# Attention stage: scheduling of the value-output split, the first score and transpose steps, and the weight-split lead

A Trainium2 kernel in Tile, reviewed for correctness before it was run.

## The reference

~~~python
import jax, jax.numpy as jnp
from jax import lax
import numpy as np
D_MODEL = 1024
BATCH = 1
SEQ = 256
DEPTH = 2
N_MIXERS = 2
N_HEADS = 16
HEAD_DIM = D_MODEL // N_HEADS
MOBA_BLOCK = 256
MOBA_TOPK = 3
Q_CHUNK = 32
ROPE_THETA = 10000.0
CONV_WIDTH = 3
D_FF = 2816
RMS_EPS = 1e-6
NEG_INF = -1e30
N_CONV_LAYERS = (DEPTH + 1) // 2
N_ATTN_LAYERS = DEPTH // 2
kernel_name = "hybrid_shortconv_moba_convffn"
def rmsnorm(x, g):
    xf = x.astype(jnp.float32)
    var = jnp.mean(xf * xf, axis=-1, keepdims=True)
    return (xf * lax.rsqrt(var + RMS_EPS)).astype(x.dtype) * g
def causal_dwconv(x, w):
    S = x.shape[1]
    xp = jnp.pad(x, ((0, 0), (CONV_WIDTH - 1, 0), (0, 0)))
    y = xp[:, 0:S] * w[0]
    for j in range(1, CONV_WIDTH):
        y = y + xp[:, j:j + S] * w[j]
    return y
def short_conv_mixer(h, w_in, w_conv, w_out):
    bcv = h @ w_in
    b, c, v = jnp.split(bcv, 3, axis=-1)
    return (b * causal_dwconv(c * v, w_conv)) @ w_out
def rope(x, pos):
    half = HEAD_DIM // 2
    inv = ROPE_THETA ** (-jnp.arange(half, dtype=jnp.float32) / half)
    ang = pos.astype(jnp.float32)[:, None] * inv[None, :]
    cos = jnp.cos(ang).astype(x.dtype)
    sin = jnp.sin(ang).astype(x.dtype)
    x1, x2 = x[..., :half], x[..., half:]
    return jnp.concatenate([x1 * cos - x2 * sin, x2 * cos + x1 * sin], axis=-1)
def moba_attention(h, w_qkv, w_o):
    Bsz, S, _ = h.shape
    qkv = (h @ w_qkv).reshape(Bsz, S, 3, N_HEADS, HEAD_DIM)
    q = jnp.transpose(qkv[:, :, 0], (0, 2, 1, 3))
    k = jnp.transpose(qkv[:, :, 1], (0, 2, 1, 3))
    v = jnp.transpose(qkv[:, :, 2], (0, 2, 1, 3))
    pos = jnp.arange(S, dtype=jnp.int32)
    q = rope(q, pos) * (HEAD_DIM ** -0.5)
    k = rope(k, pos)
    n_blocks = -(-S // MOBA_BLOCK)
    pad = n_blocks * MOBA_BLOCK - S
    k = jnp.pad(k, ((0, 0), (0, 0), (0, pad), (0, 0)))
    v = jnp.pad(v, ((0, 0), (0, 0), (0, pad), (0, 0)))
    k_blocks = k.reshape(Bsz, N_HEADS, n_blocks, MOBA_BLOCK, HEAD_DIM)
    v_blocks = v.reshape(Bsz, N_HEADS, n_blocks, MOBA_BLOCK, HEAD_DIM)
    k_mean = jnp.mean(k_blocks.astype(jnp.float32), axis=3).astype(k.dtype)
    topk = min(MOBA_TOPK, n_blocks)
    b_idx = jnp.arange(Bsz)[:, None, None, None]
    h_idx = jnp.arange(N_HEADS)[None, :, None, None]
    block_ids = jnp.arange(n_blocks)
    key_off = jnp.arange(MOBA_BLOCK)
    q_off = jnp.arange(Q_CHUNK)
    def chunk(c):
        q0 = c * Q_CHUNK
        qc = lax.dynamic_slice_in_dim(q, q0, Q_CHUNK, axis=2)
        qpos = q0 + q_off
        own = q0 // MOBA_BLOCK
        gate = jnp.einsum('bhqd,bhnd->bhqn', qc, k_mean).astype(jnp.float32)
        gate = jnp.where((block_ids < own)[None, None, None, :], gate, NEG_INF)
        _, top_i = lax.top_k(gate, topk)
        rank_valid = jnp.arange(topk) < jnp.minimum(own, MOBA_TOPK)
        kg = k_blocks[b_idx, h_idx, top_i]
        vg = v_blocks[b_idx, h_idx, top_i]
        s_sel = jnp.einsum('bhqd,bhqnjd->bhqnj', qc, kg).astype(jnp.float32)
        s_sel = jnp.where(rank_valid[:, None], s_sel, NEG_INF)
        s_sel = s_sel.reshape(Bsz, N_HEADS, Q_CHUNK, topk * MOBA_BLOCK)
        ko = lax.dynamic_slice_in_dim(k, own * MOBA_BLOCK, MOBA_BLOCK, axis=2)
        vo = lax.dynamic_slice_in_dim(v, own * MOBA_BLOCK, MOBA_BLOCK, axis=2)
        s_own = jnp.einsum('bhqd,bhjd->bhqj', qc, ko).astype(jnp.float32)
        kpos = own * MOBA_BLOCK + key_off
        s_own = jnp.where(kpos[None, :] <= qpos[:, None], s_own, NEG_INF)
        p = jax.nn.softmax(jnp.concatenate([s_sel, s_own], axis=-1), axis=-1).astype(v.dtype)
        p_sel = p[..., :topk * MOBA_BLOCK].reshape(Bsz, N_HEADS, Q_CHUNK, topk, MOBA_BLOCK)
        p_own = p[..., topk * MOBA_BLOCK:]
        return (jnp.einsum('bhqnj,bhqnjd->bhqd', p_sel, vg)
                + jnp.einsum('bhqj,bhjd->bhqd', p_own, vo))
    o = lax.map(chunk, jnp.arange(S // Q_CHUNK))
    o = jnp.transpose(o, (1, 0, 3, 2, 4)).reshape(Bsz, S, N_HEADS * HEAD_DIM)
    return o @ w_o
def conv_ffn(h, w_up, w_conv, w_down):
    gu = causal_dwconv(h @ w_up, w_conv)
    g, u = jnp.split(gu, 2, axis=-1)
    return (jax.nn.silu(g) * u) @ w_down
def setup_inputs(seed: int = 0) -> dict:
    key = jax.random.key(seed)
    ks = jax.random.split(key, 16)
    D = D_MODEL
    f32 = jnp.float32
    def nrm(k, shape, scale):
        return jax.random.normal(k, shape, dtype=f32) * scale
    return {
        "x": nrm(ks[0], (BATCH, SEQ, D), 1.0),
        "mix_norm": 1.0 + nrm(ks[1], (DEPTH, D), 0.02),
        "sc_w_in": nrm(ks[2], (N_CONV_LAYERS, D, 3 * D), D ** -0.5),
        "sc_w_conv": nrm(ks[3], (N_CONV_LAYERS, CONV_WIDTH, D), CONV_WIDTH ** -0.5),
        "sc_w_out": nrm(ks[4], (N_CONV_LAYERS, D, D), D ** -0.5),
        "moba_w_qkv": nrm(ks[5], (N_ATTN_LAYERS, D, 3 * D), D ** -0.5),
        "moba_w_o": nrm(ks[6], (N_ATTN_LAYERS, D, D), D ** -0.5),
        "ffn_norm": 1.0 + nrm(ks[7], (DEPTH, D), 0.02),
        "ffn_w_up": nrm(ks[8], (DEPTH, D, 2 * D_FF), D ** -0.5),
        "ffn_w_conv": nrm(ks[9], (DEPTH, CONV_WIDTH, 2 * D_FF), CONV_WIDTH ** -0.5),
        "ffn_w_down": nrm(ks[10], (DEPTH, D_FF, D), D_FF ** -0.5),
        "final_norm": 1.0 + nrm(ks[11], (D,), 0.02),
    }
def reference(x, mix_norm, sc_w_in, sc_w_conv, sc_w_out, moba_w_qkv, moba_w_o,
              ffn_norm, ffn_w_up, ffn_w_conv, ffn_w_down, final_norm):
    for i in range(DEPTH):
        h = rmsnorm(x, mix_norm[i])
        j = i // N_MIXERS
        if i % N_MIXERS == 0:
            x = x + short_conv_mixer(h, sc_w_in[j], sc_w_conv[j], sc_w_out[j])
        else:
            x = x + moba_attention(h, moba_w_qkv[j], moba_w_o[j])
        x = x + conv_ffn(rmsnorm(x, ffn_norm[i]), ffn_w_up[i], ffn_w_conv[i], ffn_w_down[i])
    return rmsnorm(x, final_norm)
_drawn_inputs = setup_inputs
def setup_inputs(seed=0):
    import zlib
    import numpy as np
    out = dict(_drawn_inputs(seed))
    spreads = {}
    factors = {'ffn_norm': 3.469, 'final_norm': 2.827}
    for name, (base, spread) in spreads.items():
        noise = np.random.default_rng([zlib.crc32(name.encode()), seed]).standard_normal(out[name].shape)
        drawn = base * np.exp(spread * noise) if base else spread * noise
        out[name] = __import__('jax').numpy.asarray(drawn.astype(out[name].dtype))
    for name, factor in factors.items():
        out[name] = (out[name] * factor).astype(out[name].dtype)
    return out
~~~

## The kernel before

This version passed the check below.

~~~python
from contextlib import ExitStack
import numpy as np
import concourse.bass as bass
import concourse.tile as tile
from concourse import mybir
from concourse._compat import with_exitstack
F32 = mybir.dt.float32
F32R = mybir.dt.float32r
AF = mybir.ActivationFunctionType
ALU = mybir.AluOpType
P = 128
D = 1024
T = 256
DFF = 2816
NH = 16
HD = 64
ND = D // P
NF = DFF // P
EPS = 1e-6
NEG = -1e30
U = 1024
U0 = 3 * P
LAG_MIX = 3
LAG_FFN = 4
NG = 4
GROUPS = 4
LOADS = 4
SPLITS = 6
NBIG = 14
NT = 10
NPS = 7
WARM = 8
FIRST = [(0,), (1,), (2, 3), (4, 5), (6, 7)]
def weight_plan():
    plan = [("first", n) for n in range(len(FIRST))]
    for j in range(ND):
        if j:
            plan += [("in", 0, 1, j), ("in", 0, 2, j), ("in", 0, 0, j)]
        if j >= LAG_MIX:
            plan.append(("out", 0, j - LAG_MIX))
    plan += [("out", 0, j) for j in range(ND - LAG_MIX, ND)]
    for layer in range(2):
        if layer == 1:
            for g in range(GROUPS):
                plan += [(n, g, half) for n in "qk" for half in range(2)]
                if g in (0, GROUPS - 1):
                    plan += [("v", g // 2, c) for c in range(4)]
            plan += [("o", m) for m in range(ND)]
        for j in range(NF):
            plan += [("up", layer, 0, j), ("up", layer, 1, j)]
            if j >= LAG_FFN:
                plan.append(("down", layer, j - LAG_FFN))
        plan += [("down", layer, j) for j in range(NF - LAG_FFN, NF)]
    return plan
PLAN = weight_plan()
INDEX = {k: i for i, k in enumerate(PLAN)}
NU = len(PLAN)
WIDTH = [U0 * len(FIRST[k[1]]) if k[0] == "first" else U for k in PLAN]
CHUNKS = [[0, 1], [2], [3], [4], [5]]
while CHUNKS[-1][-1] + 1 < NU:
    _s = CHUNKS[-1][-1] + 1
    CHUNKS.append(list(range(_s, min(_s + 2, NU))))
CHUNK_OF = {u: (c, sum(WIDTH[v] for v in us if v < u)) for c, us in enumerate(CHUNKS) for u in us}
CHUNK_WIDTH = [sum(WIDTH[u] for u in us) for us in CHUNKS]
CHUNK_START = [P * sum(CHUNK_WIDTH[:c]) for c in range(len(CHUNKS))]
class InOrder:
    def __init__(self, tc, engine):
        self.tc, self.engine, self.last = tc, engine, None
    def __getattr__(self, name):
        f = getattr(self.engine, name)
        def call(*args, **kw):
            r = f(*args, **kw)
            if self.last is not None:
                self.tc.add_manual_dep(
                    r.ins,
                    self.last.name,
                    mybir.DependencyInfo(
                        mybir.DependencyClass.NoSync, mybir.DependencyReason.DATA
                    ),
                    reason="issue order",
                )
            self.last = r.ins
            return r
        return call
@with_exitstack
def trunk(ctx: ExitStack, tc: tile.TileContext, x, wall, small, ropes, masks, final, out):
    nc = tc.nc
    V, S, G, E, Q = (
        InOrder(tc, e) for e in (nc.vector, nc.scalar, nc.gpsimd, nc.tensor, nc.sync)
    )
    cp = ctx.enter_context(tc.tile_pool(name="cp", bufs=1))
    wp = ctx.enter_context(tc.tile_pool(name="wp", bufs=LOADS))
    ap_ = ctx.enter_context(tc.tile_pool(name="act", bufs=2))
    pp = ctx.enter_context(tc.tile_pool(name="pp", bufs=4, space=bass.MemoryType.PSUM))
    head = cp.tile([P, NG * ND + 2 * T], F32, name="head")
    gn_c = head[:, : NG * ND]
    xt = [head[:, NG * ND :].rearrange("p (a t) -> p a t", a=2)]
    xt += [cp.tile([P, 2, T], F32, name=f"xt{i}") for i in range(1, 4)]
    sm = cp.tile([P, 3 * ND + 2 * 3 * 2 * NF], F32, name="sm")
    rope = cp.tile([P, 3, T], F32, name="rope")
    mk = cp.tile([P, P + T], F32, name="mk")
    ones = cp.tile([P, P], F32, name="ones")
    def gain(i, m):
        return gn_c[:, i * ND + m : i * ND + m + 1]
    def mix_tap(t, j):
        o = t * ND + j
        return sm[:, o : o + 1]
    def ffn_tap(layer, t, half, j):
        o = 3 * ND + ((layer * 3 + t) * 2 + half) * NF + j
        return sm[:, o : o + 1]
    state = {"dma": 0, "split": 0}
    raw, hi, lo = {}, {}, {}
    def load_chunk():
        c = state["dma"]
        state["dma"] += 1
        w = CHUNK_WIDTH[c]
        raw[c] = wp.tile([P, w], F32, name=f"raw{c}", tag="raw", bufs=LOADS)
        s = CHUNK_START[c]
        src = wall[s : s + P * w].rearrange("(p f) -> p f", p=P)
        cuts = [0, U0, w] if c == 0 else [0, w]
        for a, b in zip(cuts, cuts[1:]):
            Q.dma_start(raw[c][:, a:b], src[:, a:b])
    def load_x(queue, a, b):
        o = NG * ND + 2 * T
        if b <= o:
            queue.dma_start(head[:, a:b], x[:, a:b])
        else:
            dst = xt[1 + (a - o) // (2 * T)]
            queue.dma_start(dst, x[:, a:b].rearrange("p (a t) -> p a t", a=2))
    def split_next():
        u = state["split"]
        if u >= NU:
            return
        state["split"] += 1
        c, o = CHUNK_OF[u]
        while state["dma"] <= min(c + LOADS - 1, len(CHUNKS) - 1):
            load_chunk()
        w = WIDTH[u]
        src = raw[c][:, o : o + w]
        hi[u] = wp.tile([P, w], F32R, name=f"hi{u}", tag="hi", bufs=SPLITS)
        lo[u] = wp.tile([P, w], F32R, name=f"lo{u}", tag="lo", bufs=SPLITS)
        if u == 0:
            V.tensor_copy(hi[u], src)
        else:
            S.activation(hi[u], src, AF.Copy)
        V.tensor_sub(lo[u], src, hi[u].bitcast(F32))
    def unit(key):
        u = INDEX[key]
        while state["split"] <= u:
            split_next()
        return hi[u], lo[u]
    tasks = []
    def spawn(*gens):
        tasks.extend(gens)
    def slot(splits=1):
        for _ in range(splits):
            split_next()
        for g in sorted(tasks, key=lambda g: g.__name__ == "rotate"):
            if next(g, StopIteration) is StopIteration:
                tasks.remove(g)
    def bank(name, tag="b"):
        return pp.tile([P, 2, T], F32, name=name, tag=tag, bufs=4)
    class Norm:
        def __init__(self):
            self.xh, self.xl, self.sq, self.total = [None] * ND, [None] * ND, [], None
    def xslice(m):
        return xt[m // 2][:, m % 2, :]
    def square(i, pair, nm):
        nm.sq.append(pair_tile(f"sq{i}_{pair}"))
        S.activation(nm.sq[-1], xt[pair], AF.Square)
    def sum_squares(i, nm):
        a, b, c, d = nm.sq
        V.tensor_add(a, a, b)
        V.tensor_add(c, c, d)
        yield
        V.tensor_add(a, a, c)
        nm.total = half_tile(f"total{i}")
        V.tensor_add(nm.total, a[:, 0, :], a[:, 1, :])
    def scaled(i, ms, nm):
        for m in ms:
            xh = ap_.tile([P, T], F32R, name=f"xh{i}_{m}", tag=f"xh{m}", bufs=1)
            xl = ap_.tile([P, T], F32R, name=f"xl{i}_{m}", tag=f"xl{m}", bufs=1)
            S.activation(xh, xslice(m), AF.Copy, scale=gain(i, m))
            V.scalar_tensor_tensor(
                xl, xslice(m), gain(i, m), xh.bitcast(F32), op0=ALU.mult, op1=ALU.subtract
            )
            nm.xh[m], nm.xl[m] = xh, xl
    def prep(i, pair, nm, splits=2):
        scaled(i, (2 * pair, 2 * pair + 1), nm)
        if pair:
            square(i, pair - 1, nm)
        if pair == 3:
            square(i, pair, nm)
            for _ in range(splits):
                split_next()
            for _ in sum_squares(i, nm):
                pass
    def table(func):
        t = ap_.tile([P, 1], F32, name="table", tag="table", bufs=1)
        S.activation(t, ones[:, 0:1], func)
    def finish_norm(i, nm, squared=False, cols=False, tag="b"):
        ps = bank(f"ss{i}", tag=tag)
        total = nm.total
        E.matmul(ps[:, 0, :], ones, total, start=True, stop=True)
        if cols:
            for t in range(2):
                E.matmul(
                    ps[:, 1, t : t + 1],
                    total[:, t * P : (t + 1) * P],
                    ones[:, 0:1],
                    start=False,
                    stop=True,
                    skip_group_check=True,
                )
        n = T + 2 if cols else T
        rms = ap_.tile([P, T + 2], F32, name=f"rms{i}", tag="rms", bufs=1)
        ss = ps.rearrange("p a t -> p (a t)")[:, :n]
        S.activation(rms[:, :n], ss, AF.Sqrt, bias=eps, scale=1.0 / D)
        nm.r = ap_.tile([P, T + 2], F32, name=f"rstd{i}", tag="rstd", bufs=2)
        V.reciprocal(nm.r[:, :n], rms[:, :n])
        if squared:
            nm.r2 = ap_.tile([P, T], F32, name=f"rstd2{i}", tag="rstd2", bufs=1)
            V.tensor_mul(nm.r2, nm.r[:, :T], nm.r[:, :T])
    def passes(dst, w, a, start, stop):
        wh, wl = w
        ah, al = a
        kw = {"skip_group_check": True}
        E.matmul(dst, wh, ah, start=start, stop=False, **kw)
        E.matmul(dst, wh, al, start=False, stop=False, **kw)
        E.matmul(dst, wl, ah, start=False, stop=stop, **kw)
    def project(dst, w, nm, ks=range(ND), start=True):
        wh, wl = w
        for k in ks:
            s = slice(k * P, (k + 1) * P)
            passes(
                dst, (wh[:, s], wl[:, s]), (nm.xh[k], nm.xl[k]), start=start and k == 0, stop=k == ND - 1
            )
    class Accum:
        def __init__(self, name):
            self.b = [bank(f"{name}{i}", tag="a") for i in range(4)]
        def add(self, key, a, first, last, ms=range(ND)):
            wh, wl = unit(key)
            for m in ms:
                s = slice(m * P, (m + 1) * P)
                passes(
                    self.b[m // 2][:, m % 2, :],
                    (wh[:, s], wl[:, s]),
                    a,
                    start=first and m % 2 == 0,
                    stop=last,
                )
        def finish(self, keys, parts, then):
            for pair in range(4):
                for m in (2 * pair, 2 * pair + 1):
                    for n, (key, a) in enumerate(zip(keys, parts)):
                        self.add(key, a, False, n == len(keys) - 1, [m])
                V.tensor_add(xt[pair], xt[pair], self.b[pair])
                if pair:
                    then(pair - 1)
            then(3)
    class TokenAccum:
        def __init__(self, name):
            self.b = [
                [bank(f"{name}{t}{h}", tag="a").rearrange("p a t -> p (a t)") for h in range(2)]
                for t in range(2)
            ]
        def seed(self):
            for t in range(2):
                for m in range(ND):
                    E.matmul(
                        self.b[t][m // 4][:, m % 4 * P : (m % 4 + 1) * P],
                        xslice(m)[:, t * P : (t + 1) * P],
                        ident,
                        is_transpose=True,
                        start=m % 4 == 0,
                        stop=False,
                        skip_group_check=True,
                    )
        def add(self, key, a, first, last, ts=range(2), hs=range(2)):
            if first:
                self.seed()
            wh, wl = unit(key)
            kw = {"skip_group_check": True}
            for t in ts:
                ah, al = (v[:, t * P : (t + 1) * P] for v in a)
                for h in hs:
                    s = slice(h * 512, (h + 1) * 512)
                    dst = self.b[t][h]
                    E.matmul(dst, ah, wh[:, s], start=False, stop=False, **kw)
                    E.matmul(dst, al, wh[:, s], start=False, stop=False, **kw)
                    E.matmul(dst, ah, wl[:, s], start=False, stop=last, **kw)
        def finish(self, keys, parts, then):
            for t in range(2):
                for h in range(2):
                    for n, (key, a) in enumerate(zip(keys, parts)):
                        self.add(key, a, False, n == len(keys) - 1, [t], [h])
                self.norm(t)
        def norm(self, t):
            ss, rms, r = (
                ap_.tile([P, 3], F32, name=f"{n}4_{t}", tag=f"{n}4", bufs=2)
                for n in ("ss", "rms", "r")
            )
            for h in range(2):
                sq = pair_tile(f"sq4_{t}{h}").rearrange("p a t -> p (a t)")
                S.activation(sq, self.b[t][h], AF.Square, accum_out=ss[:, h : h + 1])
            V.tensor_scalar(ss[:, 2:3], ss[:, 0:1], 1.0 / D, EPS, op0=ALU.mult, op1=ALU.add)
            S.activation(rms[:, 0:1], ss[:, 1:2], AF.Sqrt, bias=ss[:, 2:3], scale=1.0 / D)
            V.reciprocal(r[:, 0:1], rms[:, 0:1])
            for h in range(2):
                s = slice(h * 512, (h + 1) * 512)
                o = pair_tile(f"of{t}{h}").rearrange("p a t -> p (a t)")
                V.scalar_tensor_tensor(
                    o, self.b[t][h], r[:, 0:1], gain_row[:, s], op0=ALU.mult, op1=ALU.mult
                )
                (Q if h else S).dma_start(out[t * P : (t + 1) * P, s], o)
    def split_act(h, l, v):
        S.activation(h, v, AF.Copy)
        V.tensor_sub(l, v, h.bitcast(F32))
    def half_tile(name):
        return ap_.tile([P, T], F32, name=name, tag="t", bufs=NT)
    def pair_tile(name):
        return ap_.tile([P, 2, T], F32, name=name, tag="big", bufs=NBIG)
    def split_tiles(name):
        return tuple(
            ap_.tile([P, T], F32R, name=name + c, tag="ps" + c, bufs=NPS) for c in "hl"
        )
    def taps(y, src, w):
        S.activation(y, src, AF.Copy, scale=w(2))
        V.scalar_tensor_tensor(y[:, 1:], src[:, : T - 1], w(1), y[:, 1:], op0=ALU.mult, op1=ALU.add)
        V.scalar_tensor_tensor(y[:, 2:], src[:, : T - 2], w(0), y[:, 2:], op0=ALU.mult, op1=ALU.add)
    V.memset(ones, 1.0)
    eps = cp.tile([P, 1], F32, name="eps")
    V.memset(eps, EPS)
    o = NG * ND
    load_chunk()
    load_x(S, 0, o + T)
    load_x(S, o + T, o + 2 * T)
    load_chunk()
    load_x(S, o + 2 * T, o + 4 * T)
    load_chunk()
    load_x(Q, o + 4 * T, o + 6 * T)
    load_chunk()
    load_x(Q, o + 6 * T, o + 8 * T)
    Q.dma_start(sm, small)
    ident = mk[:, 0:P]
    causal1 = mk[:, P : P + T]
    causal0 = causal1[:, P:T]
    table(AF.Sqrt)
    busy = bank("busy", tag="a")
    for _ in range(WARM):
        E.matmul(busy[:, 0, :P], ones, ones, start=True, stop=True)
    nm = Norm()
    ys = {}
    def mix_cv(j, cv_ps, out_y):
        cn, cv, y = (half_tile(f"{n}{j}") for n in ("cn", "cv", "y"))
        V.tensor_mul(cn, cv_ps[:, 0, :], nm0.r2)
        V.tensor_mul(cv, cv_ps[:, 1, :], cn)
        yield
        taps(y, cv, lambda t: mix_tap(t, j))
        G.tensor_mul(y, y, nm0.r[:, :T])
        out_y.append(y)
    def mix_b(j, b_ps, in_y, wait=1):
        for _ in range(wait):
            yield
        yb = half_tile(f"yb{j}")
        V.tensor_mul(yb, b_ps[:, 0, :], in_y[0])
        yield
        ys[j] = split_tiles(f"ys{j}")
        split_act(*ys[j], yb)
    nm0 = nm
    cv_ps, b_ps = bank("cv0", tag="a"), bank("b0", tag="a")
    dsts = (cv_ps[:, 0, :], cv_ps[:, 1, :], b_ps[:, 0, :])
    for n, ks in enumerate(FIRST):
        wh, wl = unit(("first", n))
        scaled(0, ks, nm)
        for part, (w, x_) in enumerate(((wh, nm.xh), (wl, nm.xh), (wh, nm.xl))):
            for k in ks:
                for i, dst in enumerate(dsts):
                    c = i * len(ks) + k - ks[0]
                    E.matmul(
                        dst,
                        w[:, c * P : (c + 1) * P],
                        x_[k],
                        start=k == 0 and part == 0 and i != 1,
                        stop=k == 7 and part == 2,
                        skip_group_check=True,
                    )
    square(0, 0, nm)
    square(0, 1, nm)
    split_next()
    split_next()
    square(0, 2, nm)
    square(0, 3, nm)
    split_next()
    sums = sum_squares(0, nm)
    box0, cv0_ps, b0_ps = [], cv_ps, b_ps
    for j in range(1, ND):
        cv_ps, b_ps, box = bank(f"cv{j}"), bank(f"b{j}"), []
        project(cv_ps[:, 0, :], unit(("in", 0, 1, j)), nm)
        if j == 1:
            next(sums)
        slot(1 + (j == 3))
        project(cv_ps[:, 1, :], unit(("in", 0, 2, j)), nm, start=False)
        if j == 1:
            next(sums, None)
        else:
            spawn(mix_cv(j, cv_ps, box))
        slot()
        project(b_ps[:, 0, :], unit(("in", 0, 0, j)), nm)
        if j == 1:
            finish_norm(0, nm, squared=True, tag="a")
            spawn(mix_cv(0, cv0_ps, box0), mix_b(0, b0_ps, box0, 2), mix_cv(1, cv_ps, box))
        spawn(mix_b(j, b_ps, box, 1 + (j == 1)))
        slot()
        if j >= LAG_MIX:
            if j == LAG_MIX:
                acc = Accum("mo")
            acc.add(("out", 0, j - LAG_MIX), ys[j - LAG_MIX], j == LAG_MIX, False)
            slot()
    for j in range(ND - LAG_MIX, ND - 2):
        acc.add(("out", 0, j), ys[j], False, False)
        slot()
    while tasks:
        slot(0)
    nm = Norm()
    acc.finish(
        [("out", 0, j) for j in (ND - 2, ND - 1)],
        [ys[j] for j in (ND - 2, ND - 1)],
        lambda pair: prep(1, pair, nm),
    )
    def ffn(layer, nm, i, then):
        acc, ps = (TokenAccum if then is None else Accum)(f"fo{layer}"), {}
        gus = {}
        def whole(j):
            gn, y = pair_tile(f"gn{layer}_{j}"), pair_tile(f"gy{layer}_{j}")
            s, p = half_tile(f"s{layer}_{j}"), half_tile(f"p{layer}_{j}")
            V.tensor_mul(gn, gus[j], nm.r[:, None, :T].to_broadcast([P, 2, T]))
            yield
            for h in range(2):
                taps(y[:, h, :], gn[:, h, :], lambda t: ffn_tap(layer, t, h, j))
            yield
            S.activation(s, y[:, 0, :], AF.Silu)
            V.tensor_mul(p, s, y[:, 1, :])
            yield
            ps[j] = split_tiles(f"ps{layer}_{j}")
            split_act(*ps[j], p)
        for j in range(NF):
            if layer == 0 and j == 2:
                Q.dma_start(rope, ropes)
                Q.dma_start(mk, masks)
            gu = gus[j] = bank(f"gu{layer}_{j}")
            wg, wu = unit(("up", layer, 0, j)), unit(("up", layer, 1, j))
            if j == 0:
                for ks in ((0, 1), (2, 3), (4, 5), (6, 7)):
                    project(gu[:, 0, :], wg, nm, ks)
                    project(gu[:, 1, :], wu, nm, ks, start=False)
                slot()
                slot()
            else:
                project(gu[:, 0, :], wg, nm)
                slot()
                project(gu[:, 1, :], wu, nm, start=False)
                if j == 1:
                    finish_norm(i, nm)
                    table(AF.Silu)
                    spawn(whole(0))
                spawn(whole(j))
                slot()
            if j >= LAG_FFN:
                acc.add(("down", layer, j - LAG_FFN), ps[j - LAG_FFN], j == LAG_FFN, False)
                slot()
        for j in range(NF - LAG_FFN, NF - 2):
            acc.add(("down", layer, j), ps[j], False, False)
            slot()
        while tasks:
            slot(0)
        table(AF.Sqrt)
        acc.finish(
            [("down", layer, j) for j in (NF - 2, NF - 1)],
            [ps[j] for j in (NF - 2, NF - 1)],
            then,
        )
    nm2 = Norm()
    ffn(0, nm, 1, lambda pair: prep(2, pair, nm2))
    nm = nm2
    vt = [cp.tile([P, NH, HD], F32, name=f"vt{t}") for t in range(2)]
    qkr, probs, pts, os_, held = {}, {}, {}, {}, []
    def rotate(n, g, i, ps):
        a, b = pair_tile(f"{n}a{g}"), pair_tile(f"{n}b{g}")
        V.tensor_mul(a, ps[0][:, i : i + 1, :].to_broadcast([P, 2, T]), rope[:, 1:3, :])
        yield
        V.tensor_mul(b, ps[1][:, i : i + 1, :].to_broadcast([P, 2, T]), rope[:, 0:2, :])
        V.tensor_add(a, a, b)
        qkr[n, g] = a
    def group(g):
        ps = [bank(f"qk{g}_0"), None]
        for i, n in enumerate("qk"):
            if g == 0 and i == 0:
                ps[1] = bank(f"qk{g}_1")
                units = [unit((n, g, half)) for half in range(2)]
                for ks in ((0, 1), (2, 3), (4, 5), (6, 7)):
                    for half in range(2):
                        project(ps[half][:, 0, :], units[half], nm, ks)
            for half in range(2):
                if ps[half] is None:
                    ps[half] = bank(f"qk{g}_{half}")
                if g or i:
                    project(ps[half][:, i, :], unit((n, g, half)), nm, start=i == 0)
                if half == 0:
                    (held.append if g == 0 else spawn)(rotate(n, g, i, ps))
                slot()
                yield
    def v_stage(half):
        vps = [bank(f"v{half}_{t}").rearrange("p a t -> p (a t)") for t in range(2)]
        for c in range(4):
            wh, wl = unit(("v", half, c))
            for k2 in range(2):
                k = 2 * c + k2
                s = slice(k2 * 512, (k2 + 1) * 512)
                for t in range(2):
                    ts_ = slice(t * P, (t + 1) * P)
                    kw = {"skip_group_check": True}
                    E.matmul(vps[t], nm.xh[k][:, ts_], wh[:, s], start=k == 0, stop=False, **kw)
                    E.matmul(vps[t], nm.xl[k][:, ts_], wh[:, s], start=False, stop=False, **kw)
                    E.matmul(vps[t], nm.xh[k][:, ts_], wl[:, s], start=False, stop=k == 7, **kw)
            if c == 3:
                spawn(evac_v(half, vps))
            slot()
            yield
    def evac_v(half, vps):
        for t in range(2):
            S.activation(
                vt[t][:, half * 8 : half * 8 + 8, :],
                vps[t].rearrange("p (h d) -> p h d", d=HD),
                AF.Copy,
                scale=nm.r[:, T + t : T + t + 1],
            )
        yield
    SPANS = ((0, T, 1), (T, T + P, 0))
    def scores(g):
        q, k = qkr.pop(("q", g)), qkr.pop(("k", g))
        ps = [bank(f"s{g}_{h}", tag="a").rearrange("p a t -> p (a t)") for h in range(4)]
        for half in range(2):
            for c0, c1, t in SPANS:
                for h in range(4):
                    rows = slice(32 * h, 32 * h + 32)
                    E.matmul(
                        ps[h][:, c0:c1],
                        q[rows, half, t * P : (t + 1) * P],
                        k[rows, half, : c1 - c0],
                        start=half == 0 and t == 1,
                        stop=half == 1,
                        skip_group_check=True,
                    )
        spawn(softmax(g, ps))
    def softmax(g, ps):
        sm = [pair_tile(f"sm{g}_{h}").rearrange("p a t -> p (a t)") for h in range(4)]
        mx, nmx, sums, inv = (
            ap_.tile([P, 8], F32, name=f"{n}{g}", tag=n) for n in ("mx", "nmx", "sums", "inv")
        )
        parts = [(2 * h + t, h, slice(c0, c1)) for h in range(4) for c0, c1, t in SPANS]
        for c, h, cols in parts:
            V.tensor_tensor_reduce(
                sm[h][:, cols], ps[h][:, cols], causal1 if c % 2 else causal0,
                op0=ALU.add, op1=ALU.max, scale=1.0, scalar=NEG, accum_out=mx[:, c : c + 1],
            )
            if c % 4 == 2:
                two = slice(2 * h - 2, 2 * h + 2)
                V.tensor_scalar(nmx[:, two], mx[:, two], -(HD**-0.5), None, op0=ALU.mult)
        yield
        for c, h, cols in parts:
            v = sm[h][:, cols]
            S.activation(
                v, v, AF.Exp, bias=nmx[:, c : c + 1], scale=HD**-0.5, accum_out=sums[:, c : c + 1]
            )
        yield
        V.reciprocal(inv, sums)
        for c, h, cols in parts:
            v = sm[h][:, cols]
            V.tensor_scalar(v, v, inv[:, c : c + 1], None, op0=ALU.mult)
        probs[g] = sm
    def transpose(g):
        sm = probs.pop(g)
        pts[g] = []
        for h in range(4):
            pt = bank(f"pt{g}_{h}", tag="a").rearrange("p a t -> p (a t)")
            E.transpose(pt[:, 0:P], sm[h][:, T : T + P], ident)
            E.transpose(pt[:, P:T], sm[h][:, 0:P], ident)
            E.transpose(pt[:, T : T + P], sm[h][:, P:T], ident)
            sb = pair_tile(f"ptsb{g}_{h}").rearrange("p a t -> p (a t)")[:, : T + P]
            S.activation(sb, pt[:, : T + P], AF.Copy)
            pts[g].append(sb)
    def values(g):
        pt = pts.pop(g)
        o = bank(f"o{g}")
        for e in range(2):
            for t in range(2):
                for h in (2 * e, 2 * e + 1):
                    E.matmul(
                        o[h % 2 * HD : (h % 2 + 1) * HD, e, t * P : T],
                        vt[t][:, 4 * g + h, :],
                        pt[h][:, T * t : T * t + (T if t == 0 else P)],
                        start=e == 0 and t == 0,
                        stop=t == 1,
                        skip_group_check=True,
                    )
        hl = [ap_.tile([P, 2, T], F32R, name=f"o{c}{g}", tag=f"o{c}{g}", bufs=1) for c in "hl"]
        split_act(*hl, o)
        for e in range(2):
            os_[2 * g + e] = tuple(v[:, e, :] for v in hl)
    def stage(*gens):
        for g in gens:
            yield from g
    split_next()
    steps = stage(group(0), v_stage(0))
    for n, _ in enumerate(steps):
        if n == 2:
            finish_norm(2, nm, cols=True)
            V.tensor_mul(rope, rope, nm.r[:, None, :T].to_broadcast([P, 3, T]))
            spawn(*held)
            table(AF.Exp)
        if n == 6:
            scores(0)
    for g in range(1, GROUPS):
        last = g == GROUPS - 1
        steps = stage(group(g), *([v_stage(1)] if last else []))
        for n, _ in enumerate(steps):
            if n == 2 and g == 1:
                transpose(0)
            if n == 0 and g > 1:
                scores(g - 1)
                values(g - 2)
            if n == 3 and g > 1:
                transpose(g - 1)
            if n == 4:
                scores(g)
    transpose(GROUPS - 1)
    values(GROUPS - 2)
    def part(m, ps, ks):
        wh, wl = unit(("o", m))
        for k in ks:
            s = slice(k * P, (k + 1) * P)
            passes(
                ps[:, m % 2, :],
                (wh[:, s], wl[:, s]),
                os_[k],
                start=m % 2 == 0 and k == 0,
                stop=k == ND - 1,
            )
    nm = Norm()
    for pair in range(4):
        ps = bank(f"ao{pair}")
        if pair == 0:
            part(0, ps, range(4))
            values(GROUPS - 1)
            part(0, ps, (4, 5))
            part(1, ps, range(6))
            slot()
            part(0, ps, (6, 7))
            part(1, ps, (6, 7))
            table(AF.Sqrt)
            slot()
        else:
            for m in (2 * pair, 2 * pair + 1):
                part(m, ps, range(ND))
                slot()
        V.tensor_add(xt[pair], xt[pair], ps)
        prep(3, pair, nm, splits=0)
    gain_row = cp.tile([P, D], F32, name="gain_row")
    Q.dma_start(gain_row, final.to_broadcast([P, D]))
    ffn(1, nm, 3, None)
def shape_constants():
    half = HD // 2
    inv = np.float32(10000.0) ** (-np.arange(half, dtype=np.float32) / np.float32(half))
    ang = np.arange(T, dtype=np.float32)[:, None] * inv.astype(np.float32)[None, :]
    cos, sin = np.cos(ang).T, np.sin(ang).T
    c4, s4 = np.concatenate([cos] * 4, 0), np.concatenate([sin] * 4, 0)
    ropes = np.stack([-s4, c4, s4], 1).astype(np.float32)
    masks = np.zeros((P, P + T), np.float32)
    masks[:, :P] = np.eye(P)
    row, col = np.arange(P)[:, None], np.arange(P)[None, :]
    masks[:, 2 * P : 3 * P] = np.where(col <= row, 0.0, NEG)
    return ropes, masks
def kernel(**inputs):
    import concourse.bacc as bacc
    from concourse.bass_utils import run_bass_kernel_spmd
    a = {k: np.asarray(v) for k, v in inputs.items()}
    def columns(w, c):
        return w[:, c].reshape(ND, P, len(c)).transpose(1, 0, 2)
    def head_columns(base, g, half):
        h = base + 4 * g * HD + np.arange(4 * HD).reshape(4, 2, HD // 2)
        return h[:, half].reshape(-1)
    def weight(key):
        kind = key[0]
        if kind == "first":
            w = a["sc_w_in"][0].reshape(ND, P, 3, ND, P)[list(FIRST[key[1]]), :, :, 0, :]
            return w[:, :, [1, 2, 0]].transpose(1, 2, 0, 3)
        if kind == "in":
            return columns(a["sc_w_in"][0], key[2] * D + key[3] * P + np.arange(P))
        if kind == "out":
            return a["sc_w_out"][0][key[2] * P : (key[2] + 1) * P]
        if kind == "up":
            return columns(a["ffn_w_up"][key[1]], key[2] * DFF + key[3] * P + np.arange(P))
        if kind == "down":
            return a["ffn_w_down"][key[1]][key[2] * P : (key[2] + 1) * P]
        if kind == "v":
            w = a["moba_w_qkv"][0][:, 2 * D + key[1] * 512 : 2 * D + (key[1] + 1) * 512]
            return w.reshape(ND, P, 512)[2 * key[2] : 2 * key[2] + 2].transpose(1, 0, 2)
        if kind in "qk":
            return columns(a["moba_w_qkv"][0], head_columns(D * "qk".index(kind), *key[1:]))
        return columns(a["moba_w_o"][0], key[1] * P + np.arange(P))
    units = [np.ascontiguousarray(weight(k)).reshape(P, -1) for k in PLAN]
    wall = np.concatenate(
        [np.concatenate([units[u] for u in us], 1).reshape(-1) for us in CHUNKS]
    )
    gains = np.stack([a["mix_norm"][0], a["ffn_norm"][0], a["mix_norm"][1], a["ffn_norm"][1]])
    small = np.concatenate(
        [a["sc_w_conv"][0].reshape(3 * ND, P), a["ffn_w_conv"].reshape(2 * 3 * 2 * NF, P)]
    ).T
    ropes, masks = shape_constants()
    x = a["x"][0].T.reshape(ND, P, T).transpose(1, 0, 2).reshape(P, ND * T)
    arrays = {
        "x": np.concatenate([gains.reshape(NG * ND, P).T, x], 1),
        "wall": wall,
        "small": small,
        "ropes": ropes,
        "masks": masks,
        "final": a["final_norm"].reshape(1, D),
    }
    arrays = {k: np.ascontiguousarray(v) for k, v in arrays.items()}
    nc = bacc.Bacc("TRN2", target_bir_lowering=False, num_devices=1)
    args = [
        nc.dram_tensor(n, v.shape, mybir.dt.from_np(v.dtype), kind="ExternalInput").ap()
        for n, v in arrays.items()
    ]
    args.append(nc.dram_tensor("out", (T, D), F32, kind="ExternalOutput").ap())
    with tile.TileContext(nc) as tc:
        trunk(tc, *args)
    r = run_bass_kernel_spmd(nc, [arrays], core_ids=[0])
    got = np.asarray(r.results[0]["out"])
    return np.ascontiguousarray(got.reshape(1, T, D))
~~~

## The change

The change smooths the attention phase of the second layer. The hi/lo split of each group's attention output becomes a queued task, so that it is issued inside the next slot and does not sit at the head of the Scalar and Vector queues straight after the value matmuls. The first group's scores move one step later, behind the V projection, and its transposes move with them so that every transpose in the loop is at step 3. The extra weight split before the attention stage is dropped.

~~~diff
--- before.py
+++ after.py
@@ -604,34 +604,34 @@
                         stop=t == 1,
                         skip_group_check=True,
                     )
         hl = [ap_.tile([P, 2, T], F32R, name=f"o{c}{g}", tag=f"o{c}{g}", bufs=1) for c in "hl"]
-        split_act(*hl, o)
         for e in range(2):
             os_[2 * g + e] = tuple(v[:, e, :] for v in hl)
+        def split_values():
+            split_act(*hl, o)
+            yield
+        spawn(split_values())
     def stage(*gens):
         for g in gens:
             yield from g
-    split_next()
     steps = stage(group(0), v_stage(0))
     for n, _ in enumerate(steps):
         if n == 2:
             finish_norm(2, nm, cols=True)
             V.tensor_mul(rope, rope, nm.r[:, None, :T].to_broadcast([P, 3, T]))
             spawn(*held)
             table(AF.Exp)
-        if n == 6:
+        if n == 7:
             scores(0)
     for g in range(1, GROUPS):
         last = g == GROUPS - 1
         steps = stage(group(g), *([v_stage(1)] if last else []))
         for n, _ in enumerate(steps):
-            if n == 2 and g == 1:
-                transpose(0)
             if n == 0 and g > 1:
                 scores(g - 1)
                 values(g - 2)
-            if n == 3 and g > 1:
+            if n == 3:
                 transpose(g - 1)
             if n == 4:
                 scores(g)
     transpose(GROUPS - 1)
~~~

## The check

The check is the build for the chip, then a run in the instruction-level simulator with its race detector on. The run must end, and the outputs must be finite and agree with the reference within bounds. The ways it can end:

A. it passes
B. a data race: two accesses to the same memory (SBUF, PSUM or DRAM) that nothing orders, a PSUM bank conflict among them
C. a semaphore race: a wait that different increments can meet, or an increment or clear that is not ordered with a wait and can change what the wait sees
D. deadlock or hang: instructions wait on each other for ever, whether the build finds the cycle, the simulator stops, or the run times out
E. NaN or inf turns up in an output or on the way
F. wrong values: finite, but they differ from the reference by more than the check allows
G. a read of memory that was never written or still holds another tile's data, or an access out of bounds
H. the build refuses the kernel: no space, an operand or instruction that the hardware rules do not allow, or a check of the builder such as low-precision accumulation
I. the chip stops the program with an error

## The review, before the run

**Step counts.** `group(g)` yields four times and `v_stage` four times. `stage(group(0), v_stage(0))` therefore gives n = 0..7, and `if n == 7: scores(0)` is reached. The held rotates are spawned at n = 2 and run at the slots of n = 3 and n = 4, so `qkr` is filled by then.

**softmax(0) before transpose(0).** The softmax now starts in group 1. Its three phases run at the slots of n = 0, 1 and 2, and `probs[0]` is set at the last. `transpose(0)` at n = 3 finds it. For g = 2 and 3, scores at n = 0 put the phases at n = 1, 2 and 3, and the transpose follows the n = 3 slot. `scores(3)` at n = 4 leaves the slots of n = 5, 6 and 7. All safe.

**PSUM tag "a", four banks.** The banks of `scores(0)` are freed by the first softmax phase at n = 0 of group 1, before `transpose(0)` takes four at n = 3. Later groups alternate in the same way. Safe.

**PSUM tag "b", four banks.** The order is qk2_0, o0, qk2_1, qk3_0, o1, qk3_1, v1_0, v1_1, o2, ao0, o3. The delayed split holds o0 and o1 for one more slot. At v1_1, qk3_0, o1 and qk3_1 already have their last readers earlier in program order. At o3 only o2, ao0 and o3 are live. No slot cycle.

**Tag "big", 14 slots.** The peak is about 12: four ptsb of group 2, four sm and four ptsb of group 3. Safe.

**Weight splits.** Dropping `split_next()` only shortens the lead, and `unit()` still splits on demand. Reuse of six hi/lo slots and four raw slots gets no tighter.

**The delayed split: the least trusted place.** `values(g)` now publishes `os_[2 * g + e]` at once, but the only writes of the `hl` tiles sit in `split_values`, which runs only when some later `slot()` is called. Each group needs a slot between `values(g)` and its first reader in `part`.

- Groups 0 and 1: `values` runs at n = 0 of groups 2 and 3, and the slot of n = 1 emits the split. Safe.
- Group 3: `values(GROUPS - 1)` is followed by `slot()` before `part(0, ps, (6, 7))`. Safe.
- Group 2: `values(GROUPS - 2)` comes after the loop. What follows is `part(0, ps, range(4))`, `values(GROUPS - 1)`, `part(0, ps, (4, 5))`, `part(1, ps, range(6))`, and only then `slot()`. `unit()` inside `part` calls `split_next`, which never runs `tasks`; `transpose` and `values` call no slot either.

So `os_[4]` and `os_[5]` are read before anything writes them. `part(0, ps, (4, 5))` issues six matmuls on them, and k = 4, 5 of `part(1, ps, range(6))` issue six more. The tags `oh2` and `ol2` have `bufs=1` and belong to this group alone, so no earlier data is there.

Tile derives dependencies from program order. With no earlier writer, these matmuls get no read-after-write edge. The later `S.activation` and `V.tensor_sub` are instead ordered after them as write-after-read. That order means there is no data race, and the wrong order is fixed deterministically. The tile does not even have a slot by write at that point. Either the tool refuses the read, or the simulator reads never-written SBUF, which is NaN, into the accumulation of ao0.

The old code called `split_act(*hl, o)` inside `values`, so the write always preceded the read.

**Alternatives.** If nothing flags the read itself, the NaN travels through `xt[0]` to the output. A builder that cannot place a tile whose first access is a read could report a refusal or a deadlock. Every route starts from the same unwritten read.

Chances: A 3%, B 2%, C 1%, D 9%, E 10%, F 3%, G 64%, H 7%, I 1%.
Forecast: G.

## The result

The version read memory that it had not written, or went out of bounds.

~~~text
RuntimeError: Attempt to read data for sbuf tensor oh2_4701 (id: 664) accessed memory that's uninitialized
~~~

## The repair

A later version passed the same check. Against the failing version:

~~~diff
--- before.py
+++ after.py
@@ -590,7 +590,7 @@
             sb = pair_tile(f"ptsb{g}_{h}").rearrange("p a t -> p (a t)")[:, : T + P]
             S.activation(sb, pt[:, : T + P], AF.Copy)
             pts[g].append(sb)
-    def values(g):
+    def values(g, now=False):
         pt = pts.pop(g)
         o = bank(f"o{g}")
         for e in range(2):
@@ -611,6 +611,8 @@
             split_act(*hl, o)
             yield
         spawn(split_values())
+        if now:
+            next(tasks[-1])
     def stage(*gens):
         for g in gens:
             yield from g
@@ -635,7 +637,7 @@
             if n == 4:
                 scores(g)
     transpose(GROUPS - 1)
-    values(GROUPS - 2)
+    values(GROUPS - 2, True)
     def part(m, ps, ks):
         wh, wl = unit(("o", m))
         for k in ks:
@@ -652,7 +654,7 @@
         ps = bank(f"ao{pair}")
         if pair == 0:
             part(0, ps, range(4))
-            values(GROUPS - 1)
+            values(GROUPS - 1, True)
             part(0, ps, (4, 5))
             part(1, ps, range(6))
             slot()
~~~

## Which parts matter

Each of these was run through the same check:

- only the part of the repair at lines 593 to 593 (from `def values(g):`) of the failing version: read memory that it had not written, or went out of bounds, as before
- the repair without its part at lines 614 to 614 (from `def stage(*gens):`) of the failing version: read memory that it had not written, or went out of bounds, as before
- the repair without its part at lines 638 to 638 (from `values(GROUPS - 2)`) of the failing version: read memory that it had not written, or went out of bounds, as before
- the repair without its part at lines 655 to 655 (from `values(GROUPS - 1)`) of the failing version: passed the check

## Why

The fault lies in splitting publication from production in `values(g)`. The failing version still sets `os_[2 * g + e]` at once, but moves `split_act(*hl, o)`, the only write of the `hl` tiles, into the generator `split_values`. It then only queues that generator with `spawn(split_values())`. `spawn` appends to `tasks`, and nothing runs a queued task except a call of `slot()`.

For groups 0 and 1 the delay is harmless. `values` runs after step n = 0 of the next but one group, and the slot of step n = 1 emits the split long before `part` exists.

For group 2 it is not. In code order after the last loop come:

1. `transpose(GROUPS - 1)`, with no slot;
2. `values(GROUPS - 2)`, which queues the split of group 2;
3. `part(0, ps, range(4))`, which reads only groups 0 and 1;
4. `values(GROUPS - 1)`, which queues the split of group 3;
5. `part(0, ps, (4, 5))`, which reads `os_[4]` and `os_[5]`, the two halves of group 2's tiles;
6. `part(1, ps, range(6))`, which reads them again;
7. `slot()`, the first place where group 2's split can be emitted.

`unit` inside `part` may call `split_next`, but that splits weights and never walks `tasks`. Steps 5 and 6 therefore issue 12 matmuls on group 2's tiles, two output columns by two k values by three passes, before either tile has a write.

The name in the message fits. The tiles are named `f"o{c}{g}"`, so c = "h" and g = 2 give `oh2`. The first matmul in `passes` uses `ah`, the high part, so the high tile is the first one read. Its tag `oh2` has `bufs=1` and no other user, so no earlier write of that tile exists. The checker reports memory that is "uninitialized".

The repair adds a parameter `now` and, after the spawn, `if now:` with `next(tasks[-1])`. `spawn` has just appended the split, so `tasks[-1]` is that generator, and `next` runs it up to its `yield`. The split is thereby issued inside `values`. The generator stays in the list, and the next `slot()` only finishes and removes it, so nothing is written twice. `values(GROUPS - 2, True)` uses this for group 2. This cures the order itself: the write now precedes every read in the code.

The runs separate the parts. The signature alone fails as before. Without the `if now:` lines the flag does nothing, and the failure is the same. Without the change at `values(GROUPS - 2)` it is also the same. Without the change at `values(GROUPS - 1)` the version passes, because the `slot()` of step 7 already stands before `part(0, ps, (6, 7))`. That fourth part is not needed for this check; it only issues group 3's split earlier.

The other edits have nothing to do with the fault. The move of `scores(0)` to n = 7, the transposes at n = 3 and the dropped `split_next()` all remain in the version that passed.

The evidence does not settle what the matmuls would have produced, nor which of the eight of the 12 that read `oh2` raised the message; the code makes the first one of step 5 the likely one. A slot placed between `values(GROUPS - 2)` and step 5 should also cure it (not run).

## On a chip

Yes, the harm would be real: those matmuls are issued before the split writes the tiles, so they would add products of whatever bytes lie in that SBUF space into the attention output, and the result would be wrong unless those bytes happened to equal the split's values. This rests on the code, where no write precedes the read; nothing shown tells what the bytes would hold or whether the chip would report anything.

## The review in hindsight

The review was right. The deciding step was to ask, for each group, whether a `slot()` stands between `values(g)` and the first `part` that reads the group. It listed the calls after the loop and noted that "`unit()` inside `part` calls `split_next`, which never runs `tasks`". With its remark that `transpose` and `values` call no slot either, that closed the routes by which the split might have been emitted in time.

It also cleared group 3 for the right reason, and the run that passed without the change at `values(GROUPS - 1)` confirms it.

One side remark pointed to endings that the run did not take. "The tile does not even have a slot by write at that point" was used to keep a builder refusal or a deadlock open. The message names a placed SBUF tensor with an id, so allocation did not stop this kernel. The forecast did not depend on that remark.

## What to carry to other kernels

When a write is moved out of a function into a queued task, find for every call of that function the point where the queue is next drained, and compare it with the first reader. Check the calls after the main loop one by one: here the steady trips and the last group were safe, and only the group in between had no drain before its reader. Publishing a handle in a Python dictionary says nothing about whether the instruction that fills the tile has been issued.
